# A change to a kernel

A Trainium2 kernel in Tile. Each change is traced through the code before it is run; then its result is given, and at the end why.

## The inputs

From the reference program:

~~~python
D_MODEL = 1024
BATCH = 1
SEQ = 256
DEPTH = 2
DEC_BATCH = 8
DEC_SEQ = 1
PAST_LEN = 2048
PAGE_SIZE = 128
N_MIXERS = 2
N_RWKV = (DEPTH + 1) // 2
N_RET = DEPTH // 2
RW_HEAD = 64
RW_HEADS = D_MODEL // RW_HEAD
RW_DECAY_LORA = 64
RW_AAA_LORA = 64
RW_GATE_LORA = 128
RW_GN_EPS = 64e-5
RET_HEADS = 4
RET_DK = D_MODEL // RET_HEADS
RET_DV = 2 * RET_DK
RET_CHUNK = 128
RET_GN_EPS = 1e-6
ROPE_BASE = 10000.0
D_FF = 2816
FFN_RES = 0.5
RMS_EPS = 1e-6
kernel_name = 'rwkv7_retnet_macaron_hybrid_step'
RWKV_KEYS = ('rw_mu', 'rw_w0', 'rw_w1', 'rw_w2', 'rw_a0', 'rw_a1', 'rw_a2', 'rw_g1', 'rw_g2',
             'rw_kk', 'rw_ka', 'rw_rk', 'rw_wr', 'rw_wk', 'rw_wv', 'rw_wo', 'rw_lnx_g', 'rw_lnx_b')
RET_KEYS = ('ret_wq', 'ret_wk', 'ret_wv', 'ret_wg', 'ret_wo')
~~~

The reference program's inputs, by name, type and shape:

~~~text
x_prompt: float32 [1, 256, 1024]
x_sample: float32 [8, 1, 1024]
state_rwkv_shift: float32 [1, 8, 1024]
state_rwkv_wkv: float32 [1, 8, 16, 64, 64]
state_ret: float32 [1, 8, 4, 256, 512]
ln_ffn1: float32 [2, 1024]
ff1_wg: float32 [2, 1024, 2816]
ff1_wu: float32 [2, 1024, 2816]
ff1_wd: float32 [2, 2816, 1024]
ln_mix: float32 [2, 1024]
ln_ffn2: float32 [2, 1024]
ff2_wg: float32 [2, 1024, 2816]
ff2_wu: float32 [2, 1024, 2816]
ff2_wd: float32 [2, 2816, 1024]
ln_final: float32 [1024]
rw_mu: float32 [1, 6, 1024]
rw_w0: float32 [1, 1024]
rw_w1: float32 [1, 1024, 64]
rw_w2: float32 [1, 64, 1024]
rw_a0: float32 [1, 1024]
rw_a1: float32 [1, 1024, 64]
rw_a2: float32 [1, 64, 1024]
rw_g1: float32 [1, 1024, 128]
rw_g2: float32 [1, 128, 1024]
rw_kk: float32 [1, 1024]
rw_ka: float32 [1, 1024]
rw_rk: float32 [1, 16, 64]
rw_wr: float32 [1, 1024, 1024]
rw_wk: float32 [1, 1024, 1024]
rw_wv: float32 [1, 1024, 1024]
rw_wo: float32 [1, 1024, 1024]
rw_lnx_g: float32 [1, 1024]
rw_lnx_b: float32 [1, 1024]
ret_wq: float32 [1, 1024, 1024]
ret_wk: float32 [1, 1024, 1024]
ret_wv: float32 [1, 1024, 2048]
ret_wg: float32 [1, 1024, 2048]
ret_wo: float32 [1, 2048, 1024]
~~~

## The kernel

This version passes the check below. Parts that the changes do not touch are left out, as marked.

~~~python
from contextlib import ExitStack
import numpy as np
import concourse.bacc as bacc
import concourse.bass as bass
import concourse.tile as tile
from concourse import mybir
from concourse.bass_utils import run_bass_kernel_spmd
F32 = mybir.dt.float32
F32R = mybir.dt.float32r
AF = mybir.ActivationFunctionType
ALU = mybir.AluOpType
AX = mybir.AxisListType
PSUM = bass.MemoryType.PSUM
D, T, NP, NS = 1024, 264, 256, 8
KT = D // 128
# ... lines 16 to 32 left out
class Step:
    def __init__(self, ctx, nc, tc, io):
# ... lines 35 to 49 left out
        self.a_p = e(tc.tile_pool(name="a", bufs=18))
# ... lines 51 to 71 left out
    def act(self, out, in_, func=AF.Copy, scale=1.0, bias=None):
        kw = {} if bias is None else dict(bias=bias)
        ins = self.nc.scalar.activation(out=out, in_=in_, func=func, scale=scale, **kw)
        table = TABLES.get(func, self.table)
        if table != self.table:
            self.tc.keep_in_program_order(ins)
        us = 0.05 + 0.000836 * cols(out) + 0.042 * (out.dtype == F32R) + 1.3 * (table != self.table)
        us += 0.093 * (isinstance(scale, bass.AP) + (bias is not None))
        self.spent("act", us, out, in_, scale)
        self.table = table
        return ins
# ... lines 83 to 85 left out
    def tt(self, out, a, b, op=ALU.mult):
        ins = self.nc.vector.tensor_tensor(out=out, in0=a, in1=b, op=op)
        self.pin(ins)
        self.spent("dve", 0.07 + 0.00104 * cols(out), out, a, b)
    def pool_tt(self, out, a, b, op=ALU.mult):
        self.nc.gpsimd.tensor_tensor(out=out, in0=a, in1=b, op=op)
        self.spent("pool", 0.15 + 0.0021 * cols(out), out, a, b)
    def stt(self, out, a, s, b, op0=ALU.mult, op1=ALU.mult):
        ins = self.nc.vector.scalar_tensor_tensor(out=out, in0=a, scalar=s, in1=b, op0=op0, op1=op1)
        self.pin(ins)
        self.spent("dve", 0.07 + 0.00104 * cols(out) + 0.06 * isinstance(s, bass.AP), out, a, b, s)
    def ts(self, out, a, s1, s2=None, op0=ALU.mult, op1=None):
# ... lines 98 to 109 left out
    def mm(self, out, lhsT, rhs, start=True, stop=True, behind=False):
        ins = self.nc.tensor.matmul(out=out, lhsT=lhsT, rhs=rhs, start=start, stop=stop)
        if behind:
            self.tc.keep_in_program_order(ins)
        m, n = cols(lhsT), cols(rhs) / 2400
        if rhs.dtype == F32R:
            us = n + 0.003
        elif m > 64:
            us = max(4 * n, 0.215)
        elif n > 0.2:
            us = 1.1 * n
        else:
            us = max(4 * n * 0.66, 0.09) if m > 32 and not behind else 0.035
        self.spent("pe", us, out, lhsT, rhs)
# ... lines 124 to 145 left out
    def wt(self, key, k, m, whole=False):
# ... lines 147 to 165 left out
    def weave(self, main, sides=()):
        self.sides, self.rank = list(sides), {}
        at = {}
# ... lines 169 to 259 left out
        self.one = cp.tile([128, 1], F32, name="one")
# ... lines 261 to 281 left out
    def ffn_steps(self, l, which, gain, tail):
        wg, wu, wd = (f"ff{which}_{n}.{l}" for n in ("wg", "wu", "wd"))
        xg = self.xg
        with self.tc.tile_pool(name=f"h{which}{l}", bufs=1) as hp:
# ... lines 286 to 293 left out
            def out(m):
                G, U = acc.pop((wg, m)), acc.pop((wu, m))
# ... lines 296 to 307 left out
            n0 = 3 if first else 2
# ... lines 309 to 314 left out
            for m in range(n0):
                out(m)
            for m in range(n0, FT):
# ... lines 318 to 321 left out
            for m in range(KT):
# ... lines 323 to 326 left out
                z = hp.tile([128, T], F32, tag="z", name="z", bufs=2)
                self.stt(z, ps, 0.5, rs)
                self.tt(self.x[:, m, :], z, self.x[:, m, :], ALU.add)
                self.feed(m, gain, tail)
    def final(self):
# ... lines 332 to 335 left out
        for f in (0, 6, 1, 7, 2, 3, 4, 5):
            (self.pool_tt if f >= 6 else self.tt)(self.xf[:, f, :], self.xf[:, f, :], rs)
# ... lines 338 to 349 left out
def pack_w(inp, order):
    U = -(-len(order) // UT)
    W = np.zeros((U * UT, 128, 128), np.float32)
    cache = {}
    for i, (key, k, m) in enumerate(order):
# ... lines 355 to 358 left out
def pack_par(inp):
# ... lines 360 to 363 left out
    cols += [inp["rw_" + n][0].reshape(-1) for n in ("w0", "a0", "kk", "ka", "rk", "lnx_g", "lnx_b")]
    return np.ascontiguousarray(np.concatenate([c.reshape(KT, 128) for c in cols], 0).T)
EXPMH = float(np.exp(-0.5))
class Rwkv(Step):
    def rw_consts(self, p):
# ... lines 369 to 371 left out
        self.ident = c[:, CST["ident"]:CST["ident"] + 128]
# ... lines 373 to 375 left out
        self.m_ak, self.m_up = col("m_ak", 64), col("m_up", 64)
        self.m_kq = col("m_ak", 128)
        self.eye2 = col("eye2", 64)
# ... lines 379 to 384 left out
    def rwkv(self, gain):
        nc, tc, ps_, late = self.nc, self.tc, self.ps, self.late
# ... lines 387 to 389 left out
        NC = NP // 64
        r4 = lambda t: t[:, 0:NP].rearrange("p (c t) -> p c t", c=NC)
        with ExitStack() as ctx:
            e = ctx.enter_context
            P1 = e(tc.tile_pool(name="rw1", bufs=1))
            P = e(tc.tile_pool(name="rw", bufs=2))
            self.rw_consts(P1)
            def slot(name, n=T, dt=F32, tag="m", bufs=None):
                return P.tile([128, SLOT], dt, tag=tag, name=name, bufs=bufs or NM)[:, 0:n]
            same = dict(vT="mx", yl="lw", z2="kkn", z0="ta")
            def tmp(name, n=T, bufs=2):
                tag = same.get(name, name)
                return P.tile([128, n if tag in ("bs", "mv", "sd4", "nm4") else SLOT], F32, tag=tag, name=name, bufs=bufs)[:, 0:n]
            def parts(x, where="mm"):
                h, l = (slot("part", T, F32R) if w == "m" else
                        self.a_p.tile([128, T + NS], F32R, tag="a", name="part")[:, 0:T] for w in where)
                self.act(h, x)
                self.tt(l, x, h, ALU.subtract)
                return h, l
            sh, xt = self.sh, self.xt
            hv = P1.tile([128, 4, KT], F32, name="hv")
            for i, k in enumerate(("w0", "a0", "ka")):
                self.ts(hv[:, i, :], v(k), 0.5)
# ... lines 413 to 419 stand in the diff
            for p0 in (32, 96):
                nc.gpsimd.memset(X[p0:p0 + 32, :, 0:32], 0.0)
            own = lambda e: slice(64 * e, 64 * e + 64)
            oth = lambda e: slice(64 - 64 * e, 128 - 64 * e)
            wide = lambda name: P.tile([128, 512], F32, tag="w", name=name, bufs=NW)
            def scaled(key, cols):
                ws = [self.wt(key, k, 0) for k in range(KT)]
                r2 = self.raw_p.tile([128, UT, 128], F32, tag="raw", name="raw2")
                for c0, c1, mu in cols:
                    m = v(f"mu.{mu}").unsqueeze(2).to_broadcast([128, KT, c1 - c0])
                    self.tt(r2[:, :, c0:c1], self.raw[:, :, c0:c1], m)
                h2, l2 = self.split(r2)
                return ws, [(h2[:, k, :], l2[:, k, :]) for k in range(KT)]
            acc, hid, mix, go = [], [], {}, {}
            hz = [slot("hz", T + 1) for f in range(KT)]
            xx = [slot("xx") for f in range(KT)]
# ... lines 436 to 442 stand in the diff
            flat = lambda t: t.rearrange("p f b -> p (f b)")
            st = [{} for f in range(KT)]
            rnr = [None, None]
            mark = self.mark
            def stream():
                loras = [scaled("wa1", ((0, 64, 1), (64, 128, 4))), scaled("rw_g1", ((0, 128, 5),))]
                acc.extend((ps_(), ps_()) for _ in loras)
                rs = None
                for k0, k1 in ((0, TU["RK"]), (TU["RK"], KT)):
                    for (W0, W2), (Y0, Y2) in zip(loras, acc):
                        for k in range(k0, k1):
                            self.mm3(Y0[:, 0:T], W0[k], xg[k], k == 0, k == KT - 1)
                            self.mm3(Y2[:, 0:T + NS], W2[k], xt[k], k == 0, k == KT - 1)
                            yield
                    if rs is None:
                        rs = self.rms()
                        for f in range(KT):
                            nc.gpsimd.memset(hz[f][:, 0:1], 0.0)
                            self.stt(hz[f][:, 1:T + 1], self.x[:, f, :], par("ln_mix.0", f), rs)
# ... lines 462 to 472 left out
                for g in range(2):
                    kp = [ps_()[:, 0:T] for _ in range(4)]
# ... lines 475 to 481 left out
                def vs(f):
                    p = ps_()[:, 0:T]
# ... lines 484 to 489 left out
                def rs_(f):
                    p = ps_()[:, 0:T]
# ... lines 492 to 494 left out
                    st[f]["rc"] = slot("rc")
                    self.act(st[f]["rc"], p)
                    self.act(dq[:, 4, f, :], p[:, NP:T])
                    mark(f"r{f}")
                    self.beside(TU["prep"], prep(f))
                for i in range(KT + TU["IL"]):
# ... lines 501 to 504 left out
                    if i >= TU["IL"]:
                        yield from vs(i - TU["IL"])
                g2.extend(self.wt("rw_g2", 0, f) for f in range(KT))
                po = {}
                def wo(m, k):
                    if k == 0:
                        po[m] = ps_()[:, 0:T]
                    self.mm3(po[m], self.wt("rw_wo", k, m), go[k], k == 0, k == KT - 1)
                n0, n1 = TU["n0"], TU["n1"]
                for k in range(KT - 1):
                    yield f"go{k}"
                    for m in range(n0):
                        wo(m, k)
                        yield
                for m in range(n0, n1):
                    for k in range(KT - 1):
                        wo(m, k)
                        yield
                yield f"go{KT - 1}"
                for m in range(KT):
                    for k in range(KT - 1 if m < n1 else 0, KT):
                        wo(m, k)
                        yield
# ... lines 528 to 537 stand in the diff
                for p in range(KT // 2):
                    self.beside(TU["head"] + TU["headf"] * p, heads2(p))
                self.beside(TU["decode"], decode())
            def mixes(name, mu):
                if TU["wait_" + name]:
                    yield TU["wait_" + name]
# ... lines 544 to 552 left out
            def prod(p, name, k, m):
                w = self.wt("rw_w" + name, k, m, name in WHOLE)
                if name in WHOLE:
                    self.mm(p, w, mix[name, k], k == 0, k == KT - 1)
                else:
                    self.mm3(p, w, mix[name, k], k == 0, k == KT - 1)
            def hidden(rs):
                for i, (Y0, Y2) in enumerate(acc):
                    z2 = tmp("z2", T + 1)
                    z0 = tmp("z0", T)
# ... lines 563 to 566 left out
                    self.tt(z0[:, 0:NP], z0[:, 0:NP], z2[:, 0:NP], ALU.add)
                    self.tt(z0[:, NP:T], z0[:, NP:T], Y2[:, T:T + NS], ALU.add)
                    if i == 0:
                        self.act(z0[0:64, :], z0[0:64, :], AF.Tanh)
                    else:
                        self.act(z0, z0, AF.Tanh, scale=0.5)
                        self.ts(z0, z0, 0.5, 0.5, ALU.mult, ALU.add)
                    hid.append(parts(z0, "aa" if i else "mm"))
                mark("hid")
                yield
            def gather(q, f, src):
                nc.gpsimd.tensor_copy(dq[:, q, f, :], src)
            def each(fn):
                for c in range(NC):
                    for e0 in EH:
                        fn(slice(e0, e0 + 64), c)
            def quarter(p):
                return p.rearrange("p (c s) -> p c s", c=NC)
            def k_out(g, kp):
                sqs = []
                for j in range(4):
                    f = 4 * g + j
                    st[f]["k"] = slot("k")
                    self.act(st[f]["k"], kp[j])
                    sq = self.a_p.tile([128, T + NS], F32, tag="a", name="sq")[:, 0:T]
# ... lines 592 to 596 left out
            def lengths(g, sqs):
                yield f"k{g}"
                ssq = ps_()
                for j in range(4):
                    self.mm(ssq[0:16, 0:T], self.hsel[:, 4 * g + j, :], sqs[j], j == 0, j == 3)
                rn = tmp("mx")[0:16]
                self.act(rn, ssq[0:16, 0:T], AF.Sqrt)
                self.ts(rn, rn, 1e-12, None, ALU.max)
                rnr[g] = slot("rnr")[0:16]
# ... lines 606 to 608 left out
            def rates():
                yield "hid"
                for f in range(KT):
                    s_ = st[f]
                    wh, wl = wa2[f]
                    (th, tl) = hid[0]
                    zw, za = ps_()[:, 0:T], ps_()[:, 0:T]
                    for z, p0 in ((zw, 0), (za, 64)):
                        s = slice(p0, p0 + 64)
                        self.mm(z, wh[s], th[s], True, False)
                        self.mm(z, wh[s], tl[s], False, False)
                        self.mm(z, wl[s], th[s], False, True)
                    lw, ta = tmp("lw"), slot("ta")
                    self.act(lw, zw, AF.Tanh, scale=0.5, bias=hv[:, 0, f:f + 1])
                    self.act(ta, za, AF.Tanh, scale=0.5, bias=hv[:, 1, f:f + 1])
                    self.ts(lw, lw, -0.5 * EXPMH, -0.5 * EXPMH, ALU.mult, ALU.add)
                    gather(0, f, lw[:, NP:T])
                    cc = slot("cc", 256)
                    nc.vector.tensor_tensor_scan(out=cc, data0=self.rst, data1=lw[:, 0:NP],
                                                 initial=0.0, op0=ALU.mult, op1=ALU.add)
# ... lines 629 to 640 stand in the diff
                yield f"rn{f // 4}"
                if f >= TU["SW"]:
                    yield "W0"
                if f >= 2:
                    yield f"stage{f - 2}"
                s_ = st[f]
                ta, cc, pp = s_["ta"], s_["cc"], s_["pp"]
                rb = ps_()[:, 0:T]
                self.mm(rb, selT[:, f, :], rnr[f // 4])
                kkn = tmp("kkn")
                self.stt(kkn, s_["k"], par("kk", f), rb)
                t_, kd = tmp("mx"), s_["k"]
                self.act(t_, ta, AF.Identity, scale=hv[:, 2, f:f + 1], bias=hv[:, 3, f:f + 1])
                self.tt(kd, t_, kd)
                u = ta
                self.stt(u, ta, 1.0, kkn, ALU.add, ALU.mult)
# ... lines 657 to 667 stand in the diff
                for c in range(NC):
                    for e0 in EH:
                        s, lo, hi = slice(e0, e0 + 64), slice(0, 32), slice(32, 64)
                        for r, i, j in ((lo, lo, 0), (hi, hi, 0), (hi, lo, 32)):
                            self.mm(pa[e0 + r.start:e0 + r.stop, c, j:j + 32], al[s, c, r], be[s, c, i])
                self.act(Ag[:, :, 4 * f:4 * f + 4].rearrange("p s n -> p n s"), pa[:, :, 0:32])
                for e0 in EH:
# ... lines 675 to 681 stand in the diff
                for f in range(KT):
                    yield f"A{f}"
                self.turn(A3.rearrange("p r s -> p s r"), Ag)
                for m in range(31, 0, -1):
                    n = 32 - m
                    o = tm[:, 0:n, 0:m]
                    self.tt(o, V[:, m:32, m:m + 1].to_broadcast([128, n, m]),
                            A3[:, m:m + 1, 0:m].to_broadcast([128, n, m]))
                    self.tt(V[:, m:32, 0:m], V[:, m:32, 0:m], o, ALU.add)
                    if TU["INVY"] and m % TU["INVY"] == 0:
                        yield
                Xd = tm
                self.turn(Xd.rearrange("p n i -> p i n"), V)
                mark("W0")
                for e0 in EH:
                    self.turn(AT[e0:e0 + 32], Xd[e0:e0 + 32])
                for e0 in EH:
                    self.act(X[e0 + 32:e0 + 64, :, 32:64], Xd[e0 + 32:e0 + 64])
                    self.act(X[e0:e0 + 32, :, 0:32], Xd[e0:e0 + 32])
                yield
                for g in range(2):
                    py = ps_().rearrange("p (n s) -> p n s", n=16)
                    for n in range(16):
                        for e0 in EH:
                            hi = slice(e0 + 32, e0 + 64)
                            self.mm(py[e0:e0 + 32, n], AT[hi, 16 * g + n], Xd[hi, 16 * g + n])
                    for e0 in EH:
                        self.act(V[e0:e0 + 32, 16 * g:16 * g + 16], py[e0:e0 + 32])
                    yield
                for g in range(2):
                    px = ps_().rearrange("p (n s) -> p n s", n=16)
                    for n in range(16):
                        for e0 in EH:
                            lo = slice(e0, e0 + 32)
                            self.mm(px[lo, n], AT[lo, 16 * g + n], V[lo, 16 * g + n])
                    for e0 in EH:
                        self.act(X[e0:e0 + 32, 16 * g:16 * g + 16, 32:64], px[e0:e0 + 32])
                    mark(f"X{g}")
                    yield
            def prep(f):
# ... lines 722 to 725 left out
                s_ = st[f]
                rc = s_["rc"]
                self.tt(s_["rho"], r4(rc), s_["rho"])
                mark(f"rho{f}")
                yield "W0"
                self.stt(rc, rc, par("rk", f), s_["bon"])
                s_["bon"] = rc
                mark(f"bon{f}")
                yield
            def values(f, pv):
                vt = st[f]["vt"] = slot("vt")
                self.act(vt, pv)
                mark(f"v{f}")
                gather(5, f, vt[:, NP:T])
            def heads2(p):
                fs = (2 * p, 2 * p + 1)
                s2 = [st[f] for f in fs]
# ... lines 743 to 749 stand in the diff
                            for e in range(2):
                                self.mm(*fn(i, c, e), start, stop, behind)
                                behind = True
                for f in fs:
# ... lines 754 to 809 stand in the diff
                    self.mm(pbo, self.bones, s_["bon"])
# ... lines 811 to 844 stand in the diff
                ys_ = [t.rearrange("p c s -> p (c s)") for t in Y]
                sq, yn = [], []
                for i, f in enumerate(fs):
                    yc = ps_()[:, 0:256]
                    self.mm(yc, self.centre, ys_[i])
                    sq.append(slot("sq", 256))
                    self.act(sq[i], yc, AF.Square)
                    yn.append(slot("yl"))
                    self.act(yn[i][:, 0:NP], yc, scale=par("lnx_g", f))
                pr = ps_()[:, 0:64]
                for i in range(2):
                    for c in range(NC):
                        self.mm(pr[32 * c:32 * c + 32], self.rows64[:, i], c64(sq[i])[:, c], i == 0, i == 1, behind=(i, c) != (0, 0))
                sd = slot("sd", 64)
                self.act(sd, pr, AF.Sqrt, bias=epsg)
                self.vec("reciprocal", sd, out=sd)
                rd = slot("rd", 256)
                self.tt(c64(rd), sd.unsqueeze(1).to_broadcast([128, NC, 64]), self.diag.unsqueeze(2).to_broadcast([128, NC, 64]))
                yield
                for i in range(2):
                    pr = ps_()[:, 0:256]
                    self.mm(pr, self.back[:, i], rd)
                    self.tt(yn[i][:, 0:NP], yn[i][:, 0:NP], pr)
                yield "samples"
                for f, yl in zip(fs, yn):
                    pg = ps_()[:, 0:T]
                    self.mm3(pg, g2[f], hid[1], True, True)
                    self.act(yl[:, NP:T], ysT[:, f, :], scale=par("lnx_g", f))
                    self.stt(yl, yl, par("lnx_b", f), st[f]["bon"], ALU.add, ALU.add)
                    self.tt(yl, yl, pg)
# ... lines 875 to 877 left out
                if fs[1] == KT - 1:
                    self.late.dma_start(self.io["pwkv"], sto)
                yield
            def by_rows(qs):
                pq = ps_()[:, 0:384].rearrange("p (q k) -> p q k", q=6)
                for q in qs:
                    for e0 in EH:
                        s = slice(e0, e0 + 64)
                        self.mm(pq[s, q], flat(dq[s, q]), self.ident[s, s])
                self.act(R6[:, qs[0]:qs[-1] + 1], pq[:, qs[0]:qs[-1] + 1])
            def decode():
                yield "W0"
                self.act(flat(dq[:, 0]), flat(dq[:, 0]), AF.Exp)
                for f in range(KT):
                    yield f"r{f}"
                pr2, y = (P1.tile([128, 2, KT * NS], F32, name=n) for n in ("pr2", "yd"))
                fl = lambda q: flat(dq[:, q])
                for i in range(2):
                    self.tt(pr2[:, i], fl(2 + i), fl(4))
                self.tt(fl(4), fl(0), fl(4))
                yield "X1"
                def load(i):
                    S = big("dS").rearrange("p (n v) -> p n v", v=64)
                    nc.gpsimd.dma_start(S, self.io["wkvt"][:, 1024 * i:1024 * i + 1024].rearrange("p (n v) -> p n v", v=64))
                    return S
                po = ps_()[:, 0:128].rearrange("p (q n) -> p q n", q=2)
                for h in range(2):
# ... lines 905 to 921 stand in the diff
                        self.mm(po[own(e), :, 32 * h:32 * h + 32], y[:, h], self.pick[:, e])
                self.act(fl(1), po[:, 0])
                pbr = ps_()[:, 0:128].rearrange("p (q n) -> p q n", q=2)
                self.mm(pbr.rearrange("p q n -> p (q n)"), self.bones, pr2.rearrange("p q n -> p (q n)"))
                for f in range(KT):
                    yield f"v{f}"
                self.tt(y[:, 0], fl(1), pbr[:, 0])
                self.tt(y[:, 1], fl(5), pbr[:, 1])
                self.tt(y[:, 0], y[:, 0], po[:, 1], ALU.add)
                self.tt(y[:, 0], y[:, 0], y[:, 1], ALU.add)
                yield 0.2
                pc = ps_()[:, 0:64]
                self.mm(pc, self.centre, y[:, 0])
# ... lines 935 to 937 left out
                pq = ps_()[:, 0:64]
                self.mm(pq, self.bones, y[:, 1])
# ... lines 940 to 954 left out
    def new_states(self, pool):
        nc, R6 = self.nc, self.R6
        yield 8.0
        for i in range(64 // NV):
            vs, cols_ = part_of(i)
            Sd, t1, t2 = (by_value(pool.tile([128, 1024], F32, tag=n, name=n)) for n in ("Sd", "t1", "t2"))
            self.tc.keep_in_program_order(nc.sync.dma_start(Sd, by_value(self.io["wkv"][:, cols_])))
            for t, q, s in ((t1, 2, R6[:, 1, vs]), (t2, 3, R6[:, 5, vs])):
# ... lines 963 to 966 left out
            for a, op in ((R6[:, 0, :].unsqueeze(1).to_broadcast([128, NV, 64]), ALU.mult), (t1, ALU.add), (t2, ALU.add)):
                self.tt(Sd, Sd, a, op)
                yield 3.0
            self.late.dma_start(by_value(self.io["swkv"][:, cols_]), Sd)
NV = 16
def by_value(t):
# ... lines 973 to 980 stand in the diff
CST = {}
_c = 0
for _k, _w in (("ident", 128), ("bones", 128), ("hsel", 128), ("m_ak", 64), ("m_up", 64), ("eye2", 64), ("centre", 128),
               ("rows64", 64), ("back", 256), ("diag", 4), ("pick", 128), ("rst", 256)):
    CST[_k] = _c
    _c += _w
NCST = _c
def consts():
    c = np.zeros((128, NCST), np.float32)
# ... lines 990 to 994 left out
    put("ident", np.eye(128))
    put("bones", h[:, None] == h[None, :])
    hs = np.zeros((128, KT, 16))
# ... lines 998 to 1000 left out
    put("m_ak", q[:, None] < s)
    put("m_up", q[:, None] <= s)
    put("eye2", q[:, None] == s)
    put("centre", np.eye(128) - (h[:, None] == h[None, :]) / 64)
    r64, bk = np.zeros((128, 2, 32)), np.zeros((128, 2, 128))
    for i in range(2):
        for e in range(2):
            r64[64 * e:64 * e + 64, i, 2 * i + e] = 1 / 64
            bk[p % 32 == 2 * i + e, i, 64 * e:64 * e + 64] = 1
# ... lines 1010 to 1018 stand in the diff
    put("rst", r.reshape(128, 256))
    sel = np.zeros((16, KT, 2, 64), np.float32)
    for f in range(KT):
        for e in range(2):
            sel[2 * f + e, f, e] = 1
    return c, sel.reshape(16, KT, 128)
def pack_wkv(s):
    return np.ascontiguousarray(s.reshape(NS, KT, 2, 64 * 64).transpose(2, 1, 0, 3).reshape(128, 4096))
def pack_wkvt(s):
    return np.ascontiguousarray(s.reshape(NS, KT, 2, 64, 64).transpose(2, 4, 1, 0, 3).reshape(128, 4096))
def unpack_wkv(a):
    return np.ascontiguousarray(a.reshape(2, KT, NS, 64, 64).transpose(2, 1, 0, 3, 4).reshape(NS, 16, 64, 64))
RH, DK, DV = 4, 256, 512
class Ret(Rwkv):
    def states(self, pool):
        self.S_p, self.S = pool, []
    def load(self):
        i = len(self.S)
        if i < RH * NS:
# ... lines 1038 to 1041 left out
    def state(self, h, b):
        return self.S[h * NS + b]
# ... lines 1044 to 1048 left out
    def retnet(self, gain):
        nc, tc, ps_ = self.nc, self.tc, self.ps
        xg = self.xg
        with ExitStack() as ctx:
            e = ctx.enter_context
            P1 = e(tc.tile_pool(name="rt1", bufs=1))
            P = e(tc.tile_pool(name="rt", bufs=2))
            c = P1.tile([128, NRC], F32, name="rcst")
            nc.sync.dma_start(c, self.io["rcst"])
            col = lambda k, n: c[:, RC[k]:RC[k] + n]
            ident = col("ident", 128)
            dmat = col("dmat", RH * 384).rearrange("p (h n) -> p h n", h=RH)
            kdec = col("kdec", RH * 2).rearrange("p (h j) -> p h j", h=RH)
            sel = P1.tile([128, NS, 128], F32R, name="sel")
            s128 = P1.tile([128, NS], F32, name="s128")
            self.tt(s128, ident[:, 0:NS], ident[:, 32:32 + NS], ALU.add)
            self.act(sel, s128.unsqueeze(2).to_broadcast([128, NS, 128]))
            vrs = [P1.tile([128, DV], F32R, name=f"vr{i}") for i in range(2)]
# ... lines 1067 to 1069 left out
            def tmp(name, n=T, bufs=2, dt=F32):
                return P.tile([128, n], dt, tag=name, name=name, bufs=bufs)
            eps = P1.tile([128, 1], F32, name="eps")
            nc.gpsimd.memset(eps, 1e-6)
            cosr, sinr = (P1.tile([128, T], F32, name=n) for n in ("cosr", "sinr"))
            oT = {}
            ho = {}
            def stream():
                first = [ps_()[:, 0:T] for i in range(2)]
# ... lines 1079 to 1086 left out
                for h in range(RH):
# ... lines 1088 to 1096 left out
                    for m in range(4):
                        p = yield from gemm("ret_wv", 4 * h + m)
                        t = tmp("vT", T, 4)
# ... lines 1100 to 1103 left out
                    for g in ((), (0,), (1,), (2, 3))[h]:
# ... lines 1105 to 1107 left out
                        for m in range(4 * g, 4 * g + 4):
                            p = yield from gemm("ret_wg", m)
                            t = tmp("gt", T, 4)
# ... lines 1111 to 1113 left out
                n0, k3 = 4, 4 * (RH - 1)
                po = {}
                def part(m, k0, k1):
                    if k0 == 0:
                        po[m] = ps_()[:, 0:T]
# ... lines 1119 to 1213 left out
            def decode(h, q, k, vr):
# ... lines 1215 to 1222 left out
                for j0 in range(0, NS // 2, GROUP):
                    for b in range(2 * j0, 2 * (j0 + GROUP)):
                        yield f"S{h * NS + b}"
                        S = self.state(h, b)
                        pv = ps_()
# ... lines 1228 to 1237 left out
                    for j in range(last, j0 - 1, -1):
                        for kt in (1, 0):
                            for r in (1, 0):
                                g = 64 * kt + 32 * r
                                self.mm(po[g:g + 32, :], qm[:, kt, 2 * j + r, :], self.state(h, 2 * j + r)[:, kt, :],
                                        j0 == 0 and j == last, last == NS // 2 - 1 and j == j0,
                                        behind=(j, kt, r) != (last, 1, 1))
# ... lines 1245 to 1289 left out
def ret_consts():
# ... lines 1291 to 1294 left out
    half = DK // 2
# ... lines 1296 to 1302 left out
    d, kd = [], []
# ... lines 1304 to 1312 left out
def emit(tc, nc, io):
    with ExitStack() as ctx:
# ... lines 1315 to 1321 left out
        with tc.tile_pool(name="rows", bufs=1) as rp:
            s.rows_for(rp)
            s.rwkv("ln_ffn2.0")
            with tc.tile_pool(name="new", bufs=1) as np_:
                s.ffn(0, 2, "ln_ffn1.1", sides=[s.new_states(np_)])
        with tc.tile_pool(name="S", bufs=NSB) as sp:
# ... lines 1328 to 1368 left out
~~~

## The check

Each version is built for the chip and then run in the instruction-level simulator with its race detector on. The run must end, and the outputs must be finite and agree with the reference within bounds. A version can fail by a data race, a semaphore race, a deadlock, NaN or inf, wrong values, a read of memory that it has not written, or a refusal by the build. The simulator fills memory that was never written with NaN and refuses most reads of bytes that still belong to an earlier tile. Tile gives a tile its slot at its first write; tiles of one tag take their slots in the order in which the code first writes them, while other ready work may be reordered; a deadlock over slots is found when the kernel is built. The race detector takes semaphore waits and drains, with what follows from them, as order. Queue order serves between TensorE's matmuls and transposes, except in the row-tile case below; on another engine it does not order a compute instruction's write after an earlier compute instruction's read, whatever the distance. It also counts as data races, when nothing orders them, two engines on one PSUM bank and 32-partition quadrant, reads included; two matmuls from different row tiles of one tiling mode into one bank and quadrant; and two Pool instructions in which different Q7 cores both read or both write the same 16 partitions, the cores being counted from each operand's start partition. A wait on an engine's compute instruction covers its earlier compute instructions. Most reads of SBUF or PSUM bytes last written under another tensor's name are refused, padding included.

## Change 1, to the kernel above

~~~diff
--- before.py
+++ after.py
@@ -413,7 +413,8 @@
             self.ts(hv[:, 3, :], v("ka"), -0.5, 1.0, ALU.mult, ALU.add)
             epsg = P1.tile([128, 1], F32, name="epsg")
             nc.gpsimd.memset(epsg, 64e-5)
-            big = lambda name: P.tile([128, 1024], F32, tag="big", name=name, bufs=3)
+            big = lambda name: P.tile([128, 1024], F32, tag="big", name=name, bufs=NBIG)
+            kept = lambda name, n=T: self.a_p.tile([128, T + NS], F32, tag="a", name=name)[:, 0:n]
             selT = big("selT")[0:16].rearrange("p (f n) -> p f n", f=KT)
             nc.scalar.dma_start(selT, self.io["selT"])
             X = P1.tile([128, 32, 64], F32, name="X")
@@ -436,7 +437,7 @@
             sho = P1.tile([128, KT, 1 + NS], F32, name="sho")
             dq = P1.tile([128, 6, KT, NS], F32, name="dq")
             PL = P1.tile([128, NC, KT], F32, name="PL")
-            Ag = P1.tile([128, 32, 32], F32, name="Ag")
+            Ag, AT = (big(k).rearrange("p (a b) -> p a b", b=32) for k in ("Ag", "AT"))
             sto = P1.tile([128, KT, 64], F32, name="sto")
             ysT = P1.tile([128, KT, NS], F32, name="ysT")
             R6 = self.R6
@@ -528,10 +529,9 @@
                     self.tt(self.x[:, m, :], po[m], self.x[:, m, :], ALU.add)
                     self.feed(m, gain)
             wa2, g2 = [], []
-            A3, AT = (P1.tile([128, 32, 32], F32, name=k) for k in ("A3", "AT"))
             def mixed(name, mu, f):
                 whole = name in WHOLE or name == "v"
-                x = slot("x" + name) if whole else tmp("mx")
+                x = kept("xv") if name == "v" else slot("x" + name) if whole else tmp("mx")
                 self.stt(x, xx[f], par(f"mu.{mu}", f), hz[f][:, 1:T + 1], ALU.mult, ALU.add)
                 mix[name, f] = x if whole else parts(x, TU["w" + name])
             def heads():
@@ -629,12 +629,12 @@
                     self.spent("dve", 0.34, cc, lw)
                     yield
                     cc = quarter(cc)
-                    pp = slot("pp", 260).rearrange("p (c t) -> p c t", c=NC)
-                    nc.gpsimd.memset(pp[:, :, 0:1], 1.0)
-                    self.act(pp[:, :, 1:65], cc, AF.Exp)
+                    pr = P.tile([128, 512], F32, tag="pr", name="pr", bufs=KT).rearrange("p (c i t) -> p c i t", c=NC, i=2)
+                    pp = pr[:, :, 1]
+                    self.act(pp, cc, AF.Exp)
                     self.act(cc, cc, AF.Exp, scale=-1.0)
-                    nc.gpsimd.tensor_copy(PL[:, :, f:f + 1], pp[:, :, 64:65])
-                    s_.update(ta=ta, cc=cc, pp=pp)
+                    nc.gpsimd.tensor_copy(PL[:, :, f:f + 1], pp[:, :, 63:64])
+                    s_.update(ta=ta, cc=cc, pp=pp, pr=pr)
                     mark(f"rate{f}")
             def stage(f):
                 yield f"rate{f}"
@@ -657,11 +657,12 @@
                 gather(1, f, kkn[:, NP:T])
                 nc.gpsimd.tensor_scalar(out=dq[:, 2, f, :], in0=u[:, NP:T], scalar1=-0.5, scalar2=None, op0=ALU.mult)
                 gather(3, f, kd[:, NP:T])
-                al, be, ka = (quarter(slot(n, 256)) for n in ("al", "be", "ka"))
-                self.stt(al, r4(kkn), -1.0, pp[:, :, 0:64])
+                al, be, ka = quarter(kept("al", 256)), quarter(slot("be", 256)), quarter(slot("ka", 256))
+                self.stt(al[:, :, 1:64], r4(kkn)[:, :, 1:64], -1.0, pp[:, :, 0:63])
+                nc.gpsimd.tensor_scalar(out=al[:, :, 0:1], in0=r4(kkn)[:, :, 0:1], scalar1=-1.0, scalar2=None, op0=ALU.mult)
                 self.stt(be, r4(u), 0.5, cc)
                 self.tt(ka, r4(kd), cc)
-                s_.update(rho=pp[:, :, 1:65], bon=kd, al=al, be=be, ka=ka)
+                s_.update(rho=pp, bon=kd, al=al, be=be, ka=ka)
                 mark(f"stage{f}")
                 yield
                 pa = quarter(ps_()[:, 0:256])
@@ -675,7 +676,7 @@
                     self.act(AT[e0 + 32:e0 + 64, 4 * f:4 * f + 4], pa[e0 + 32:e0 + 64, :, 32:64])
                 mark(f"A{f}")
             def inverse():
-                V, tm = (big(n).rearrange("p (a b) -> p a b", b=32) for n in ("V", "tm"))
+                V, tm, A3 = (big(n).rearrange("p (a b) -> p a b", b=32) for n in ("V", "tm", "A3"))
                 flat32 = lambda t: t.rearrange("p a b -> p (a b)")
                 nc.gpsimd.memset(V, 0.0)
                 nc.gpsimd.memset(flat32(V)[:, 0:1024:33], 1.0)
@@ -743,7 +744,7 @@
                 side = lambda i, e: oth(e) if i else own(e)
                 two = lambda: [ps_(), ps_()]
                 c64 = lambda t, n=NC: t.rearrange("p (c s) -> p c s", c=n)
-                part64 = lambda name, n=NC: c64(self.a_p.tile([128, T + NS], F32, tag="a", name=name)[:, 0:64 * n], n)
+                both = lambda name: big(name).rearrange("p (i c h s) -> p i c h s", i=2, c=NC, h=2)
                 def quads(fn, chunks=range(NC), start=True, stop=True, behind=False):
                     for c in chunks:
                         for i in range(2):
@@ -754,56 +755,52 @@
                     yield f"rho{f}"
                 if p > 1:
                     yield f"sums{p - 2}"
-                pk = two()
-                half = lambda t, h: (lambda i, c, e: t[i][side(i, e), 128 * c + 64 * h:128 * c + 64 * h + 64])
-                for h, q in ((0, "al"), (1, "rho")):
-                    quads(lambda i, c, e: (half(pk, h)(i, c, e), s2[i]["ka"][own(e), c], s2[i][q][own(e), c]))
-                KQ = [wide("KQ") for i in range(2)]
+                for i, f in enumerate(fs):
+                    self.pool_tt(s2[i]["pr"][:, :, 0], self.eye2.unsqueeze(1).to_broadcast([128, NC, 64]),
+                                 PL[:, :, f:f + 1].to_broadcast([128, NC, 64]))
+                pk, pz = two(), two()
+                c128 = lambda t, n=NC: t.rearrange("p (c h s) -> p c h s", c=n, h=2)
+                quads(lambda i, c, e: (c128(pk[i])[side(i, e), c], s2[i]["ka"][own(e), c], s2[i]["pr"][own(e), c]))
+                quads(lambda i, c, e: (c64(pz[i][:, 0:256])[side(i, e), c], s2[i]["ka"][own(e), c], s2[i]["al"][own(e), c]))
+                mask = lambda m: m.unsqueeze(1).to_broadcast([128, NC, 64])
+                kQ, KA = both("kQ"), wide("KA").rearrange("p (i c s) -> p i c s", i=2, c=NC)
                 for i in range(2):
-                    self.tt(KQ[i].rearrange("p (c n) -> p c n", c=NC), pk[i].rearrange("p (c n) -> p c n", c=NC),
-                            self.m_kq.unsqueeze(1).to_broadcast([128, NC, 128]))
-                yield
-                PI = [c64(slot("PI", 256)) for i in range(2)]
-                for i, f in enumerate(fs):
-                    self.pool_tt(PI[i], self.eye2.unsqueeze(1).to_broadcast([128, NC, 64]), PL[:, :, f:f + 1].to_broadcast([128, NC, 64]))
+                    self.act(kQ[:, i, :, 0], c128(pk[i])[:, :, 0])
+                    self.tt(kQ[:, i, :, 1], c128(pk[i])[:, :, 1], mask(self.m_up))
+                    self.tt(KA[:, i], c64(pz[i][:, 0:256]), mask(self.m_ak))
+                yield
                 pb = two()
-                quads(lambda i, c, e: (pb[i][side(i, e), 64 * c:64 * c + 64], s2[i]["be"][own(e), c], PI[i][own(e), c]))
-                quads(lambda i, c, e: (pb[i][side(i, e), 256 + 64 * c:320 + 64 * c], s2[i]["be"][own(e), c], s2[i]["rho"][own(e), c]))
-                bT, M1 = [part64("bT") for i in range(2)], [part64("M1") for i in range(2)]
+                quads(lambda i, c, e: (c128(pb[i])[side(i, e), c], s2[i]["be"][own(e), c], s2[i]["pr"][own(e), c]))
+                bM = both("bM")
                 for i in range(2):
-                    self.act(bT[i], c64(pb[i][:, 0:256]))
-                    self.tt(M1[i], c64(pb[i][:, 256:512]), self.m_up.unsqueeze(1).to_broadcast([128, NC, 64]))
+                    self.act(bM[:, i, :, 0], c128(pb[i])[:, :, 0])
+                    self.tt(bM[:, i, :, 1], c128(pb[i])[:, :, 1], mask(self.m_up))
                 yield
                 pa = ps_()[:, 0:384].rearrange("p (i c s) -> p i c s", i=2, c=NC - 1)
                 quads(lambda i, c, e: (pa[own(e), i, c - 1], s2[i]["al"][own(e), c], self.ident[own(e), own(e)]), range(1, NC))
-                aT = [part64("aT", NC - 1) for i in range(2)]
-                for i in range(2):
-                    self.act(aT[i], pa[:, i])
+                zA = both("zA")
+                self.act(zA[:, :, 1:, 1], pa)
                 yield f"v{fs[1]}"
                 pv = two()
-                quads(lambda i, c, e: (half(pv, 1)(i, c, e), s2[i]["ka"][own(e), c], PI[i][own(e), c]))
-                quads(lambda i, c, e: (half(pv, 0)(i, c, e), r4(s2[i]["vt"])[own(e), c], self.ident[own(e), own(e)]))
-                VK = [wide("VK") for i in range(2)]
+                quads(lambda i, c, e: (c64(pv[i][:, 0:256])[side(i, e), c], r4(s2[i]["vt"])[own(e), c], self.ident[own(e), own(e)]))
+                vs_ = wide("vs").rearrange("p (i c s) -> p i c s", i=2, c=NC)
                 for i in range(2):
-                    self.act(VK[i], pv[i])
+                    self.act(vs_[:, i], c64(pv[i][:, 0:256]))
                 yield
                 pz = two()
-                quads(lambda i, c, e: (pz[i][own(e), 64 * c:64 * c + 64], half(KQ, 0)(i, c, e), half(VK, 0)(i, c, e)))
-                z = [part64("z") for i in range(2)]
+                quads(lambda i, c, e: (c64(pz[i][:, 0:256])[own(e), c], KA[side(i, e), i, c], vs_[side(i, e), i, c]))
                 for i in range(2):
-                    self.act(z[i], c64(pz[i][:, 0:256]))
+                    self.act(zA[:, i, :, 0], c64(pz[i][:, 0:256]))
                 yield f"X{p // 2}"
                 if p:
                     yield f"sums{p - 1}"
                 p3 = two()
-                quads(lambda i, c, e: (p3[i][side(i, e), 64 * c:64 * c + 64], X[own(e), 4 * fs[i] + c], z[i][own(e), c]))
-                quads(lambda i, c, e: (p3[i][side(i, e), 192 + 64 * c:256 + 64 * c], X[own(e), 4 * fs[i] + c], aT[i][own(e), c - 1]),
-                      range(1, NC))
-                WT = [wide("WT") for i in range(2)]
+                quads(lambda i, c, e: (c128(p3[i])[side(i, e), c - 1], X[own(e), 4 * fs[i] + c], zA[own(e), i, c]), range(1, NC))
+                quads(lambda i, c, e: (p3[i][side(i, e), 384:448], X[own(e), 4 * fs[i] + c], zA[own(e), i, c, 0]), (0,), behind=True)
+                WT = big("WT").rearrange("p (i n) -> p i n", i=2)
                 for i in range(2):
-                    self.act(WT[i][:, 0:448], p3[i][:, 0:448])
-                w = [c64(t[:, 0:256]) for t in WT]
-                Ta = [c64(t[:, 256:448], NC - 1) for t in WT]
+                    self.act(WT[:, i, 0:448], p3[i][:, 0:448])
+                w = lambda i, c, e: WT[side(i, e), i, 128 * c - 128:128 * c - 64] if c else WT[side(i, e), i, 384:448]
                 for f, s_ in zip(fs, s2):
                     yield f"bon{f}"
                     pbo = ps_()[:, 0:T]
@@ -811,34 +808,32 @@
                     self.tt(s_["bon"], pbo, s_["vt"])
                 yield
                 pl = two()
-                for n0, t in ((0, bT), (192, M1)):
-                    quads(lambda i, c, e: (pl[i][own(e), n0 + 64 * c - 64:n0 + 64 * c], Ta[i][side(i, e), c - 1], t[i][side(i, e), c]),
-                          range(1, NC))
-                Ls, Ly = ([c64(slot(n, 192), NC - 1) for i in range(2)] for n in ("Ls", "Ly"))
+                quads(lambda i, c, e: (c128(pl[i][:, 0:384], NC - 1)[own(e), c - 1], WT[side(i, e), i, 128 * c - 64:128 * c], bM[side(i, e), i, c]),
+                      range(1, NC))
+                L = big("L")[:, 0:768].rearrange("p (i c h s) -> p i c h s", i=2, c=NC - 1, h=2)
                 for i in range(2):
-                    self.tt(Ls[i], c64(pl[i][:, 0:192], NC - 1), PI[i][:, 1:NC], ALU.add)
-                    self.tt(Ly[i], c64(pl[i][:, 192:384], NC - 1), s2[i]["rho"][:, 1:NC], ALU.add)
+                    self.tt(L[:, i], c128(pl[i][:, 0:384], NC - 1), s2[i]["pr"][:, 1:NC], ALU.add)
                 yield
                 pg = two()
                 for q in range(2):
                     for c in range(NC):
                         at = lambda i, e: pg[i][own(e), 256 * q + 64 * c:256 * q + 64 * c + 64]
-                        quads(lambda i, c, e: (at(i, e), *((half(VK, 0)(i, c, e), half(KQ, 1)(i, c, e)) if q else
-                                                          (half(VK, 1)(i, c, e), half(VK, 0)(i, c, e)))), (c,), True, False, q + c > 0)
-                        quads(lambda i, c, e: (at(i, e), *((w[i][side(i, e), c], M1[i][side(i, e), c]) if q else
-                                                          (bT[i][side(i, e), c], w[i][side(i, e), c]))), (c,), False, True, True)
-                G, Y = ([c64(slot(n, 256)) for i in range(2)] for n in ("G", "Y"))
-                for t, n0 in ((G, 0), (Y, 256)):
-                    for i in range(2):
-                        self.act(t[i], c64(pg[i][:, n0:n0 + 256]))
+                        quads(lambda i, c, e: (at(i, e), *((vs_[side(i, e), i, c], kQ[side(i, e), i, c, 1]) if q else
+                                                          (kQ[side(i, e), i, c, 0], vs_[side(i, e), i, c]))), (c,), True, False, q + c > 0)
+                        quads(lambda i, c, e: (at(i, e), *((w(i, c, e), bM[side(i, e), i, c, 1]) if q else
+                                                          (bM[side(i, e), i, c, 0], w(i, c, e)))), (c,), False, True, True)
+                GY = [wide("GY") for i in range(2)]
+                G, Y = ([c64(t[:, n:n + 256]) for t in GY] for n in (0, 256))
+                for i in range(2):
+                    self.act(GY[i], pg[i])
                 mark(f"sums{p}")
                 pS, pY = (ps_()[:, 0:384].rearrange("p (i c s) -> p i c s", i=2, c=NC - 1) for _ in range(2))
                 for c in range(1, NC):
                     yield
-                    quads(lambda i, c, e: (pS[own(e), i, c - 1], Ls[i][own(e), c - 1], G[i][own(e), c - 1]), (c,))
+                    quads(lambda i, c, e: (pS[own(e), i, c - 1], L[own(e), i, c - 1, 0], G[i][own(e), c - 1]), (c,))
                     for i in range(2):
                         self.tt(G[i][:, c] if c < NC - 1 else sto[:, fs[i]], pS[:, i, c - 1], G[i][:, c], ALU.add)
-                    quads(lambda i, c, e: (pY[own(e), i, c - 1], G[i][own(e), c - 1], Ly[i][own(e), c - 1]), (c,))
+                    quads(lambda i, c, e: (pY[own(e), i, c - 1], G[i][own(e), c - 1], L[own(e), i, c - 1, 1]), (c,))
                 yield
                 for i in range(2):
                     self.tt(Y[i][:, 1:NC], pY[:, i], Y[i][:, 1:NC], ALU.add)
@@ -905,17 +900,16 @@
                     K = big("kkr")
                     nc.gpsimd.memset(K, 0.0)
                     Ss = [load(2 * h + j) for j in range(2)]
-                    for q in range(2):
-                        nc.gpsimd.tensor_copy(K.rearrange("p (j n) -> p j n", j=2)[:, :, q:512:34],
-                                              fl(1 + 3 * q)[:, 32 * h:32 * h + 32].rearrange("p (j n) -> p j n", j=2))
-                    K = K.rearrange("p (j n m) -> p j n m", j=2, m=32)
+                    K = K.rearrange("p (f n) -> p f n", f=4)
+                    for e in range(2):
+                        for q in range(2):
+                            nc.gpsimd.tensor_copy(K[own(e), :, 16 * e + q:256:34][:, :, 0:NS], dq[own(e), 1 + 3 * q, 4 * h:4 * h + 4])
+                    K = K.rearrange("p f (b m) -> p f b m", b=NS)
                     yield TU["dS"]
                     pr = ps_()[:, 0:64]
-                    for n in range(16):
-                        for j in range(2):
-                            for e in range(2):
-                                g = 64 * j + 32 * e
-                                self.mm(pr[g:g + 32], K[own(e), j, n], Ss[j][own(e), n], n == 0, n == 15, behind=(n, j, e) != (0, 0, 0))
+                    for b in range(NS):
+                        for f in range(4):
+                            self.mm(pr[32 * f:32 * f + 32], K[:, f, b], Ss[f // 2][:, NS * (f % 2) + b], b == 0, b == NS - 1, behind=b + f > 0)
                     self.act(y[:, h], pr)
                     yield 0.2
                     for e in range(2):
@@ -973,8 +967,9 @@
     return t.rearrange("p (v k) -> p v k", v=NV)
 def part_of(i):
     return slice(NV * i, NV * i + NV), slice(NV * i * 64, NV * (i + 1) * 64)
-NM = 60
-NW = 10
+NM = 40
+NW = 8
+NBIG = 8
 TU = dict(PEF=1.0, DVEF=1.0, ACTF=1.5, LP=0.5, LD=0.12, LA=0.15, SLACK=0.2, AHEAD=1, wk='mm', wr='mm', wv='mm', IL=8, pin_stream=0, pin_hidden=1, pin_rates=0, pin_mixes=0, pin_lengths=0, pin_stage=0, pin_inverse=0, pin_prep=1, pin_head=0, pin_saved=0, vp='r7', hv=0, hw=1, hidden=8, rates=7, mixr=1, mixv=5, inverse=0, saved=4, prep=3, head=2, headf=0.01, decode=9, lengths=3, stage=7, by_step=0, HE=0, wait_r=None, wait_v='k0', PW=4, dS=5.0, SW=8, RK=3, INVY=8, pre=3.5, n0=3, n1=4)
 WHOLE = "krv"
 SLOT = 266
@@ -1010,9 +1005,9 @@
     put("rows64", r64.reshape(128, 64))
     put("back", bk.reshape(128, 256))
     put("diag", p[:, None] // 32 == np.arange(4)[None, :])
-    pk = np.zeros((2, 2, 2, 8, 2, 2, 2, 2, 2, 8))
-    for j, e, i, b, q in np.ndindex(2, 2, 2, 8, 2):
-        pk[j, e, i, b, q, e, q, j, i, b] = 1
+    pk = np.zeros((4, 2, 8, 2, 2, 2, 4, 8))
+    for f, e, b, q in np.ndindex(4, 2, 8, 2):
+        pk[f, e, b, q, e, q, f, b] = 1
     put("pick", pk.reshape(128, 128))
     r = np.ones((128, 4, 64))
     r[:, :, 0] = 0
~~~

### Trace

1. Hunks in order.
   - Tag `big` goes from 3 to `NBIG` slots; `kept` takes tiles from `self.a_p` (18 slots).
   - `Ag`, `AT` and `A3` move from `P1` to `big`.
   - `xv` moves from tag `m` to tag `a`.
   - `pp` becomes half 1 of a new 512-wide tile `pr`, 8 slots, and loses its leading 1.
   - `al` moves to tag `a` and is written in two pieces.
   - `heads2` packs pairs into `kQ`, `bM`, `zA`, `WT`, `L` (`big`) and `KA`, `vs`, `GY` (`w`).
   - `decode` gets a new `K` layout and 32-column matmuls over 128 rows. `pick` is re-indexed.
   - NM goes from 60 to 40, NW from 10 to 8, and NBIG is 8.

2. Space per partition. Added: five `big` slots, 20480 B, and `pr`, 8*2048 = 16384 B. Removed: three `P1` tiles, 12288 B; 20 slots of 266*4, padded to 1088 B each, 21760 B; two `w` slots, 4096 B. The sum is 36864 - 38144 = -1280 B. Growth is negative, so space closes.

3. Does `pr` keep the decay shift? Formerly index 0 held 1.0 and index t+1 held exp(cc[t]). Now `pp[t]` is exp(cc[t]). `al[1:64]` takes `pp[0:63]`, and `al[0]` is `-kkn`, from Pool. PL takes `pp[63]`, formerly index 64. rho formerly read 1:65 and now reads all of `pp`. The values agree. Prep overwrites rho in place; `yield f"stage{f}"`-type ordering puts the earlier readers ahead of it in the order traced, on the same tile, so dependency tracking applies. The Pool operands are in SBUF, which is legal.

4. Are both halves of `pr` written before use? `pool_tt(s2[i]["pr"][:, :, 0], ...)` writes half 0 before the `pk` quads. Half 1 is rho, after `yield f"rho{f}"`. `pk` at c=3 fills columns 384:512, so one bank is exactly full. Half 0 gives ka·PI (the old `pv` half 1), unmasked, into `kQ[...,0]`. Half 1 is masked with `m_up`, as `m_kq` did in its second 64. `KA` gets `m_ak`. `bM` likewise matches the old `bT` and `M1`.

5. `zA`: is the unwritten piece read? `self.act(zA[:, :, 1:, 1], pa)` skips c=0 of half 1. The first trip, c=1, reads `zA[own(e), i, 1]`, both halves written. The last, c=3, is the same. The c=0 matmul reads only `zA[own(e), i, 0, 0]`. No unwritten byte is read.

6. `WT`: c=1 goes to columns 0:128, c=3 to 256:384, c=0 to 384:448, and the copy reads 0:448. `w` at c=3 is 256:320 and the Ta part is 320:384. `w` at c=0 is 384:448. `L` holds 2*3*2*64 = 768 values, all from `pl` columns 0:384 plus `pr[:, 1:NC]`. Both that slice and `L[:, i]` are contiguous. The `zA` copy has three free dims, within the 4-D layout that the Trainium skill gives for operands (SBUF page).

7. Row tiles in one bank: `pk[i]` at `side(i, e)` is fed by rows `own(e)`, so each quadrant sees one row tile. `pl`, `pg` and the second `pz` write `own(e)` from rows `side(i, e)`, again one row tile per quadrant of bank i. `pa` uses `own(e)` for both. In decode every matmul into `pr` uses all 128 rows. No conflict.

8. Accumulation in decode: f picks partitions 32f..32f+31, so each group owns one quadrant. Starts come at b=0 and stops at b=7. The PSUM page clears bits per bank and quadrant, so the four interleaved groups stay separate.

9. Decode indices. `16*e+q:256:34`: e=0,q=0 gives 0..238, eight; e=1,q=1 gives 17..255, eight. Index 34b+16e+q is block b, column m = 2b+16e+q. The output row is 32f+16e+2b+q. `pk[f, e, b, q, ...]` flattens to 32f+16e+2b+q with columns e,q,f,b. `Ss[f//2]` index 8*(f%2)+b matches the (KT, NS) order of `pack_wkvt`. Values agree, and zeros come from the full memset.

10. Pool cores: the e=1 copies start at partition 64, so cores 0-3 write 64..127, where the memset of `K` used cores 4-7. The copies depend on the memset through `K`, and Tile makes waits for tracked dependencies. For a neighbouring Pool instruction on another tile no printed line settles the order. Memsets of `X[p0:p0 + 32]` beside the full-height `epsg` memset pose the same shape, which suggests it is handled but does not prove it. A small risk stays.

11. Tag `a`: after the loras, `hid[1]` holds 2, `xv` 8 until the last `vs`, and `al` up to 8. That is 18 of 18. `sq` is read in `lengths`, before stages pass `rn`, so its tiles leave on their own. The old 8 `part64` tiles per pair are gone. This fits if the left-out `parts` at the end of `heads2` does not use `a`.

12. Tag `m`: `xv`, `pp` and `al` remove 24 long-lived tiles, and PI, Ls, Ly, G, Y also leave, against a cut of 20. At the stage peak demand falls by more than the cut. Early, hz, xx, xk and xr make 32, plus k and the rates; `xv` no longer takes 8 there. It fits unless the left-out weave bunches rates before the r mixes.

13. Tag `w`: KA, vs and two GY per pair, 4. Pair p waits for `sums{p-2}` at its start. GY0, GY1 (4), pair 2's two and pair 3's two make 8. It fits.

14. Tag `big`, 8 slots. Could pairs 0 and 1 fill it before the inverse? Before W0: selT, Ag, AT, V. Pair 0 adds kQ, bM, zA, making 7. After the last stage selT leaves, A3 makes 7, and tm, first written after A3's turn has read Ag, can take the slot that Ag leaves. If pair 1 also wrote its three before A3, Ag, AT, V, kQ0, bM0, zA0, kQ1, bM1 would fill 8, and zA1 with A3 behind it would wait for ever. Pair 1 waits only for rho2 and rho3, which need no W0. The order is set by `weave`, whose lines are left out, so this stays open.

15. After X0: AT, V and tm leave by the end of X1, and pair 0 adds WT and L. 5+3 = 8 with pair 1. Decode, rank 9, adds three after X1; they release only once all three exist, and pair 0 (rank 2) is ahead of it. Plausible, tight.

16. PSUM: `pk` and `pz` take four banks in one go, but each pair is emptied by its own copies, so no bank waits on a later one.

17. Values, legality and initialisation close. The riskiest new access is the first write of `A3` in `big`. The count of step 14 closes it only if pair 1 comes after. Deadlock there is possible, not certain; the Pool core overlap ranks second. The forecast is a pass, with deadlock as the main alternative.

Verdict before the run: it passes the check (chance of passing: 60 in 100).

### Result

The version passed the check.

## Why change 1 passed

A near version failed with a data race:

~~~text
PsumBankConflict: PSUM bank conflict (core 0): PE WRITE(ps_3654) and the earlier PE WRITE(ps_3654) both use PSUM bank 4, partitions 64-95, and nothing orders them: the earlier instruction is PE instruction #2095 and engine PE is only synchronized with PE instructions through #2058. PSUM collision: two Tensor Engine matmuls from different row tiles (stationary operands at SBUF partitions 64 and 0, tiling mode 64x64) write the same PSUM bank quadrant (partitions 64-127 and 64-127) without ordering. The PE array runs different row tiles of one tiling mode concurrently; on trn2 this is NRT error 1004 (PSUM_COLLISION) at 4 or more fp32 columns per matmul and silently wrong sums at 1-2 columns.
[cut]
~~~

From that version to this one (the hunks that bear on the fault; one other is left out):

~~~diff
--- before.py
+++ after.py
@@ -759,15 +759,14 @@
                     self.pool_tt(s2[i]["pr"][:, :, 0], self.eye2.unsqueeze(1).to_broadcast([128, NC, 64]),
                                  PL[:, :, f:f + 1].to_broadcast([128, NC, 64]))
-                pk, pz = two(), ps_().rearrange("p (i c s) -> p i c s", i=2, c=NC)
+                pk, pz = two(), two()
                 c128 = lambda t, n=NC: t.rearrange("p (c h s) -> p c h s", c=n, h=2)
                 quads(lambda i, c, e: (c128(pk[i])[side(i, e), c], s2[i]["ka"][own(e), c], s2[i]["pr"][own(e), c]))
-                quads(lambda i, c, e: (pz[side(i, e), i, c], s2[i]["ka"][own(e), c], s2[i]["al"][own(e), c]))
-                mask = lambda m, n: m.unsqueeze(1).to_broadcast([128, n, 64])
+                quads(lambda i, c, e: (c64(pz[i][:, 0:256])[side(i, e), c], s2[i]["ka"][own(e), c], s2[i]["al"][own(e), c]))
+                mask = lambda m: m.unsqueeze(1).to_broadcast([128, NC, 64])
                 kQ, KA = both("kQ"), wide("KA").rearrange("p (i c s) -> p i c s", i=2, c=NC)
                 for i in range(2):
                     self.act(kQ[:, i, :, 0], c128(pk[i])[:, :, 0])
-                    self.tt(kQ[:, i, :, 1], c128(pk[i])[:, :, 1], mask(self.m_up, NC))
-                eights = lambda t: t.rearrange("p i c s -> p (i c) s")
-                self.tt(eights(KA), eights(pz), mask(self.m_ak, 2 * NC))
+                    self.tt(kQ[:, i, :, 1], c128(pk[i])[:, :, 1], mask(self.m_up))
+                    self.tt(KA[:, i], c64(pz[i][:, 0:256]), mask(self.m_ak))
                 yield
                 pb = two()
@@ -783,12 +782,14 @@
                 self.act(zA[:, :, 1:, 1], pa)
                 yield f"v{fs[1]}"
-                pv = ps_().rearrange("p (i c s) -> p i c s", i=2, c=NC)
-                quads(lambda i, c, e: (pv[side(i, e), i, c], r4(s2[i]["vt"])[own(e), c], self.ident[own(e), own(e)]))
+                pv = two()
+                quads(lambda i, c, e: (c64(pv[i][:, 0:256])[side(i, e), c], r4(s2[i]["vt"])[own(e), c], self.ident[own(e), own(e)]))
                 vs_ = wide("vs").rearrange("p (i c s) -> p i c s", i=2, c=NC)
-                self.act(eights(vs_), eights(pv))
-                yield
-                pz = ps_().rearrange("p (i c s) -> p i c s", i=2, c=NC)
-                quads(lambda i, c, e: (pz[own(e), i, c], KA[side(i, e), i, c], vs_[side(i, e), i, c]))
-                self.act(zA.rearrange("p i c h s -> p (i c) h s")[:, :, 0], eights(pz))
+                for i in range(2):
+                    self.act(vs_[:, i], c64(pv[i][:, 0:256]))
+                yield
+                pz = two()
+                quads(lambda i, c, e: (c64(pz[i][:, 0:256])[own(e), c], KA[side(i, e), i, c], vs_[side(i, e), i, c]))
+                for i in range(2):
+                    self.act(zA[:, i, :, 0], c64(pz[i][:, 0:256]))
                 yield f"X{p // 2}"
                 if p:
~~~

The easiest place to break is the packing of the matmuls of one pair's two blocks (i = 0 and 1) into PSUM. `side = lambda i, e: oth(e) if i else own(e)` swaps halves for i=1. In the first `pz`, stationary and moving rows are `own(e)`. So i=0, e=1 writes partitions 64-127 from rows 64, while i=1, e=0 writes 64-127 from rows 0.

The near version put both in one bank with `pz = ps_().rearrange("p (i c s) -> p i c s", i=2, c=NC)`. `pv` did the same. Its later `pz` wrote `own(e)` from `side(i, e)`, with the same effect.

The message shows that case: stationary operands at SBUF partitions 64 and 0, both writing 64-127, unordered. It does not say which of the three tiles is `ps_3654`; the first `pz` is likely.

The passing version uses `pk, pz = two(), two()`, `pv = two()` and `pz = two()`, so each bank quadrant is fed by one row tile. `pa`, `pS` and `pY` may keep both i in one bank, because rows and outputs are both `own(e)`.

The deciding rule stands in the check and the message. The Trainium skill's PSUM page agrees that different row tiles must not write one bank and quadrant at once.

On a chip. No chip run of this version is shown, and a pass in the simulator leaves that open.

The trace in hindsight. The forecast was right. Step 7 decided it: it matched rows to output quadrants per bank. In `heads2` it named `pk`, `pl`, `pg`, `pa` and the second `pz`, but not the first `pz`, `pb`, `pv`, `p3`, `pS` or `pY`. A recount finds one row tile per quadrant in those too.

Recounted: -1280 B in step 2, 18 tiles in step 11, 8 slots in steps 13 and 14, and the index 34b+16e+q in step 9.

Steps 11, 12, 14 and 15 leaned on left-out lines or on the unseen `weave` order, and step 10 on a guess about neighbouring Pool instructions. The pass settles the deadlock doubt for this build and the Pool overlap for the checker. Step 17 ranked the `big` slots as the riskiest place and did not mention the bank packing.

To carry over. When matmuls whose operand or output halves are swapped by an index are packed into one PSUM bank, list for each 32-partition quadrant the start rows of every stationary operand. Two different row tiles of one tiling mode on one such quadrant conflict unless they get separate banks or quadrants, or a wait or an explicit drain orders them.
